# A change to a kernel

A Trainium2 kernel in raw Bass. Each change is traced through the code before it is run; then its result is given, and at the end why.

## The inputs

From the reference program:

~~~python
D_MODEL = 1024
BATCH = 1
SEQ = 512
DEPTH = 1
DEC_BATCH = 8
DEC_SEQ = 1
PAST_LEN = 4096
PAGE_SIZE = 128
CHUNK = 128
A_HEADS = 8
A_HEAD_DIM = D_MODEL // A_HEADS
A_WIDTH = A_HEADS * A_HEAD_DIM
B_HEAD_DIM = 64
B_HEADS = D_MODEL // B_HEAD_DIM
B_WIDTH = B_HEADS * B_HEAD_DIM
W_LORA = 64
A_LORA = 64
G_LORA = 128
SHIFT_WIDTH = 3 * B_WIDTH + W_LORA + A_LORA + G_LORA
OFF_U = 0
OFF_V = A_WIDTH
OFF_SHIFT = 2 * A_WIDTH
OFF_GATE_A = OFF_SHIFT + SHIFT_WIDTH
OFF_GATE_B = OFF_GATE_A + D_MODEL
IN_COLS = OFF_GATE_B + D_MODEL
N_GROUPS = 4
EXPERTS_PER_GROUP = 8
N_EXPERTS = N_GROUPS * EXPERTS_PER_GROUP
TOP_K = 2
D_EXPERT = 256
RMS_EPS = 1e-6
LN_EPS = 1e-5
GN_EPS = 64e-5
kernel_name = 'hybrid_sgu_rwkv7_hmoe_step'
~~~

The reference program's inputs, by name, type and shape:

~~~text
x_prompt: float32 [1, 512, 1024]
x_sample: float32 [8, 1, 1024]
state_wkv: float32 [1, 8, 16, 64, 64]
state_shift: float32 [1, 8, 3328]
norm_mix_w: float32 [1, 1024]
w_in: float32 [1, 1024, 7424]
sgu_ln_w: float32 [1, 8, 128]
sgu_ln_b: float32 [1, 8, 128]
sgu_w_s: float32 [1, 8, 128, 128]
sgu_b: float32 [1, 8, 128]
rwkv_mu: float32 [1, 3328]
w_lora_up: float32 [1, 64, 1024]
w_bias: float32 [1, 1024]
a_lora_up: float32 [1, 64, 1024]
a_bias: float32 [1, 1024]
g_lora_up: float32 [1, 128, 1024]
k_k: float32 [1, 1024]
k_a: float32 [1, 1024]
r_k: float32 [1, 16, 64]
lnx_w: float32 [1, 16, 64]
lnx_b: float32 [1, 16, 64]
proj_a: float32 [1, 1024, 1024]
proj_b: float32 [1, 1024, 1024]
w_out: float32 [1, 1024, 1024]
norm_ffn_w: float32 [1, 1024]
router_group: float32 [1, 1024, 4]
router_group_bias: float32 [1, 4]
router_expert: float32 [1, 1024, 32]
router_expert_bias: float32 [1, 32]
moe_w_gate: float32 [1, 32, 1024, 256]
moe_w_up: float32 [1, 32, 1024, 256]
moe_w_down: float32 [1, 32, 256, 1024]
norm_final_w: float32 [1024]
~~~

## The kernel

This version passes the check below. Parts that the changes do not touch are left out, as marked.

~~~python
import math
from contextlib import ExitStack
import concourse.bass as bass
from concourse import mybir
F32 = mybir.dt.float32
I32 = mybir.dt.int32
ALU = mybir.AluOpType
ACT = mybir.ActivationFunctionType
AX = mybir.AxisListType
P = 128
D = 1024
NK = D // P
# ... lines 13 to 15 left out
TH = T // 2
NT = TP // P
HD = 64
NP = D // P
CH = 64
NC = TP // CH
G = 2
GP = NP // G
LEVELS = (2, 4, 8, 16, 32)
# ... lines 25 to 31 left out
NG = 4
# ... lines 33 to 46 left out
    def __init__(self, eng, sem, base=0):
        self.eng, self.sem, self.n, self.base = eng, sem, 0, base
# ... lines 49 to 64 left out
        step.did(eng.scalar_tensor_tensor(out=t, in0=t, scalar=-0.5, in1=x, op0=ALU.mult, op1=ALU.mult))
        step.wait()
        step.did(eng.scalar_tensor_tensor(out=y, in0=t, scalar=1.5, in1=y, op0=ALU.add, op1=ALU.mult))
# ... lines 68 to 73 left out
    start, rows = VEC[name]
    return m.vecs[:, start:start + rows]
def open_phase(nc):
    ctx, sems = ExitStack(), []
    def sem(name):
        sems.append(nc.alloc_semaphore(name))
        return sems[-1]
    def close():
        nc.clear_and_free_semaphores(sems)
        nc.all_engine_barrier()
    ctx.callback(close)
    return ctx, (lambda n, s, d=F32: ctx.enter_context(nc.sbuf_tensor(n, s, d))), \
        (lambda n, s, d=F32: ctx.enter_context(nc.psum_tensor(n, s, d))), sem
def constants(eng, m, step, s_ident, wide):
    def select(view, op, base, pattern, cm, fill):
        step.wait()
        step.did(eng.affine_select(out=view, in_=view, compare_op=op, fill=fill, base=base,
                                   pattern=pattern, channel_multiplier=cm))
# ... lines 92 to 105 left out
        rows = m.causal[HD * half:HD * (half + 1), :]
# ... lines 107 to 117 left out
    for half in range(2):
        own = slice(HD * half, HD * (half + 1))
# ... lines 120 to 126 left out
    step.did(eng.scalar_tensor_tensor(out=out, in0=diff[:, :], scalar=mu, in1=cols[:, 1:T + 1],
                                      op0=ALU.mult, op1=ALU.add))
    step.wait()
def first_rows(eng, m, pair, own, sem):
    other = slice(HD, P) if own.start == 0 else slice(0, HD)
    which = own.start // HD
    first = m.cum[own, pair, 0:CH]
    then = m.cum[own, pair, 1:CH + 1]
    eng.tensor_tensor(m.bk[own, pair, own], m.br[own, pair, 0:CH], m.pi[own, pair, :], ALU.mult).then_inc(sem, 1)
# ... lines 136 to 141 stand in the diff
            last = eng.matmul(out[:, h, 0:TH], weights[:, k, :], xT[:, k, h * TH:(h + 1) * TH],
                              start=(k == 0), stop=(k == NK - 1))
    return last
def w_cols(w_in, at):
    return w_in[0, :, at].rearrange("(k p) c -> p k c", p=P)
def phase_inputs(nc, m, a):
    ctx, sb, ps, sem = open_phase(nc)
    with ctx:
# ... lines 150 to 165 left out
        rows = m.k_flat[:, 0:P]
        shift_rows = m.k_flat[0:SHIFT_ROWS, P:3 * P].rearrange("r (n c) -> r n c", n=2)
        wide = m.k_flat[:, 3 * P:(4 + len(LEVELS)) * P].rearrange("p (n c) -> p n c", c=P)
        lora_w = m.v_flat[:, 0:2 * NK * P].rearrange("p (n k c) -> p n k c", n=2, c=P)
        ws = m.v_flat[:, 2 * NK * P:(2 * NK + NP) * P].rearrange("p (h s) -> p h s", s=P)
# ... lines 171 to 179 stand in the diff
        (s_step, s_proj, s_cols, s_zw, s_za, s_tw, s_ta, s_ss, s_bo, s_ss_read, s_bo_read, s_kk, s_kk2,
         s_rkk, s_r_used, s_k_used, s_v_used, s_lw_used, s_rate_used, s_ln, s_rn) = \
            (sem("r_" + n) for n in names)
        used = [s_r_used, s_k_used, s_v_used]
        lo, hi = slice(0, HD), slice(HD, P)
        psx = [psp[0][:, 0], psp[0][:, 1], psp[1][:, 0], psp[1][:, 1]]
        psl = [psz, pss]
        psv, pst, psw, ps0 = pss[:, 0], pss[:, 1], psp[0], psz[:, 0, TH:TH + NP]
        s_x = [sem(f"t_x{j}") for j in range(NT + 1)]
        s_vec, s_sq, s_ms, s_rstd, s_scaled, s_xt, s_xe, s_zero, s_table, s_vt, s_ve, s_shift, s_ident, s_const = \
# ... lines 190 to 196 stand in the diff
        s_lp, s_le, s_lstep, s_xs, s_lt = (sem("l_" + n) for n in ("p", "e", "step", "xs", "t"))
        s_ws, s_wm, s_wt, s_we = (sem("w_" + n) for n in ("ws", "wm", "t", "e"))
        def load_vec(eng, name):
            start, n = VEC[name]
            eng.dma_start(rows[start:start + n, :], m.flat[name].rearrange("(r c) -> r c", c=P)).then_inc(s_vec, 16)
        block = ctx.enter_context(nc.Block())
        @block.gpsimd
        def _(eng):
# ... lines 205 to 211 left out
            for pair in range(NP):
                eng.wait_ge(s_ex, pair + 1)
                eng.wait_ge(s_norm_used, pair + 2)
                if pair < NP - 1:
                    first_rows(eng, m, pair, lo, s_first)
                first_rows(eng, m, pair, hi, s_first)
        @block.sync
        def _(eng):
# ... lines 220 to 224 left out
            for n in range(2):
                at = OFF_SHIFT + 3 * D + n * P
                eng.dma_start(lora_w[:, n], w_cols(a["w_in"], slice(at, at + P))).then_inc(s_lora_w[n], 16)
            eng.dma_start(ws[:, :, :], a["sgu_w_s"][0].rearrange("h t s -> t h s")).then_inc(s_ws, 16)
            def load(slot, pair):
                for j in range(3):
                    eng.dma_start(w[:, slot, j], w_cols(a["w_in"], bass.ds(pair * P + (OFF_SHIFT + j * D), P)))\
                       .then_inc(s_w[slot], 16)
                eng.dma_start(lw[0:HD, slot, :], a["w_lora_up"][0, :, bass.ds(pair * P, P)]).then_inc(s_w[slot], 16)
                eng.dma_start(lw[HD:P, slot, :], a["a_lora_up"][0, :, bass.ds(pair * P, P)]).then_inc(s_w[slot], 16)
# ... lines 235 to 241 left out
        def _(eng):
# ... lines 243 to 258 left out
            eng.transpose(psv[:, 0:NVEC], rows[0:NVEC, :], m.ident[0:NVEC, 0:NVEC]).then_inc(s_vt, 1)
# ... lines 260 to 284 left out
            for i in range(NP // 2):
                for h in range(2):
                    def proj(j):
                        n = 3 * h + j
                        eng.wait_ge(s_cols, i * 6 + (n + 1))
                        project(eng, psp[n % 2], w[:, h, j], m.xT).then_inc(s_proj, 1)
                    def low_rank():
                        eng.wait_ge(s_bo_read, i * 2 + h + 1)
                        eng.wait_ge(s_ss_read, i * 2 + h + 1)
                        eng.wait_ge(s_lora, 2)
                        for half in range(2):
                            at = slice(half * TH, (half + 1) * TH)
                            zw = eng.matmul(psz[:, half, 0:TH], lw[lo, h, :], m.lora_in[lo, at], start=True, stop=True)
                            za = eng.matmul(pss[:, half, 0:TH], lw[hi, h, :], m.lora_in[hi, at], start=True, stop=True)
                        zw.then_inc(s_zw, 1)
                        za.then_inc(s_za, 1)
                    def head_sums():
# ... lines 302 to 305 left out
                        for half in range(2):
                            at = slice(half * TH, (half + 1) * TH)
                            for own, other in ((lo, hi), (hi, lo)):
                                ss = eng.matmul(pss[own, half, 0:TH], m.ones[own, 0:HD], kk2[own, at], start=True, stop=True)
                                bo = eng.matmul(psz[own, half, 0:TH], m.ones[other, 0:HD], rkk[other, at], start=True, stop=True)
                        ss.then_inc(s_ss, 1)
                        bo.then_inc(s_bo, 1)
                    eng.wait_ge(s_w[h], i * 80 + 80)
                    proj(0)
                    low_rank()
# ... lines 316 to 321 stand in the diff
            eng.wait_ge(s_zero, 1)
            eng.activation(half[:, :], ms[:, :], ACT.Square).then_inc(s_table, 1)
            for name in VEC_NAMES[0:NVEC_ACT]:
                load_vec(eng, name)
            eng.dma_start(shift_rows[:, :, :], a["state_shift"][0].rearrange("t (c p) -> (t c) p", p=P)
# ... lines 327 to 336 left out
            for j in range(2, NT):
                eng.activation(x_tile[j], x_tile[j], ACT.Copy, scale=rstd[:, j:j + 1]).then_inc(s_scaled_late, 1)
            for n in range(2):
                eng.wait_ge(s_lp, n + 1)
                eng.activation(split(xcols[:, n, 1:T + 1]), halves(psl[n]), ACT.Copy).then_inc(s_le, 1)
                eng.wait_ge(s_xs, n + 1)
                if n == 0:
                    eng.activation(m.lora_in[0:HD, :], xs[0:HD, 0, :], ACT.Tanh).then_inc(s_lora, 1)
                    eng.activation(m.lora_in[HD:P, :], xs[HD:P, 0, :], ACT.Copy).then_inc(s_lora, 1)
                else:
                    eng.activation(m.gate_in[:, :], xs[:, 1, :], ACT.Tanh, scale=0.5).then_inc(s_lt, 1)
            with eng.Fori(0, NP // 2) as i:
                for h in range(2):
                    def copy_cols(j):
                        eng.wait_ge(s_proj, i * 6 + (3 * h + j + 1))
                        eng.wait_ge(used[j], i * 2 + h + 1)
                        eng.activation(split(cols[j][:, 1:T + 1]), halves(psp[(3 * h + j) % 2]), ACT.Copy).then_inc(s_cols, 1)
# ... lines 354 to 360 left out
                    half_tanh(ta, pss, s_za, s_rate_used, 1, s_ta)
                    copy_cols(1)
                    eng.wait_ge(s_kk, i * 2 + h + 1)
                    eng.wait_ge(s_norm_used, i * 2 + h + 1)
# ... lines 365 to 367 left out
                    eng.wait_ge(s_ss_read, i * 2 + h + 2)
# ... lines 369 to 371 left out
                    pair = bass.ds(i * 2 + h, 1)
                    eng.activation(m.pi[:, pair, :], m.cum[:, pair, 1:CH + 1], ACT.Exp, scale=-1.0).then_inc(s_pi, 1)
                    eng.wait_ge(s_pi, i * 2 + h + 1)
                    eng.activation(m.cum[:, pair, 0:CH + 1], m.cum[:, pair, 0:CH + 1], ACT.Exp).then_inc(s_ex, 1)
        @block.vector
        def _(eng):
            def root(first, last):
                at = slice(first, last)
                eng.wait_ge(s_sq, NT + 1 if first else last + 1)
                eng.tensor_scalar(ms[:, at], ms[:, at], 1.0 / D, RMS_EPS, ALU.mult, ALU.add).then_inc(s_ms, 1)
                eng.wait_ge(s_ms, 2 if first else 1)
                rsqrt(eng, Steps(eng, s_rstd, RSQRT_STEPS if first else 0), rstd[:, at], ms[:, at], half[:, at])
# ... lines 384 to 396 left out
            eng.tensor_copy(m.vecs[:, :], psv[:, 0:NVEC]).then_inc(s_ve, 1)
# ... lines 398 to 436 left out
            first = step.n
            for s in used + [s_lw_used, s_rate_used, s_ss_read, s_bo_read, s_norm_used]:
                eng.sem_inc(s, 1)
            with eng.Fori(0, NP // 2) as i:
                body = Steps(eng, s_step, i * RKV_STEPS + first)
                for h in range(2):
                    pair = i * 2 + h
                    def at(t):
                        return t[:, bass.ds(pair, 1), :].rearrange("p a t -> p (a t)")
                    def col(name, add=0):
                        return m.vecs[:, bass.ds(pair + (VEC[name][0] + add), 1)]
                    def shifted(j, out):
                        eng.wait_ge(s_cols, i * 6 + (3 * h + j + 3))
                        prev = m.shift_prev[:, bass.ds(pair + j * NP, 1), :].rearrange("p a t -> p (a t)")
                        shift_mix(eng, body, m, cols[j], out, out, col("rwkv_mu", j * NP), prev)
                        last = m.shift_last[:, :, bass.ds(pair + j * NP, 1)].rearrange("p t a -> p (t a)")
                        eng.tensor_copy(last, cols[j][:, TP:T + 1]).then_inc(used[j], 1)
                    shifted(0, at(m.r))
                    eng.wait_ge(s_tw, pair + 1)
# ... lines 456 to 458 left out
                    eng.tensor_scalar(m.lw_sample[:, bass.ds(pair, 1), :].rearrange("p a t -> p (a t)"), tw[:, TP:T],
# ... lines 460 to 463 left out
                    eng.wait_ge(s_ta, pair + 1)
                    body.did(eng.tensor_scalar(rate[:, :], ta[:, :], -1.0, m.half_bias[:, 2, bass.ds(pair, 1)], ALU.add, ALU.mult))
# ... lines 466 to 470 left out
                    for own, other in ((lo, hi), (hi, lo)):
                        last = eng.scalar_tensor_tensor(out=rkk[other, :], in0=at(m.r)[own], scalar=col("r_k")[own],
                                                        in1=at(m.k)[own], op0=ALU.mult, op1=ALU.mult)
                    last.then_inc(s_rkk, 1)
                    eng.wait_ge(s_kk, pair + 1)
                    eng.scalar_tensor_tensor(out=at(m.br), in0=ta[:, :], scalar=1.0, in1=at(m.kk), op0=ALU.add, op1=ALU.mult)\
                       .then_inc(s_rate_used, 1)
                    eng.wait_ge(s_ss, pair + 1)
                    eng.tensor_scalar(split(norm[:, :]), halves(pss), 1e-24, None, ALU.max).then_inc(s_ss_read, 1)
                    shifted(2, at(m.v))
                    eng.wait_ge(s_bo, pair + 1)
                    eng.tensor_tensor(split(at(m.bonus)), halves(psz), split(at(m.v)), ALU.mult).then_inc(s_bo_read, 1)
                    eng.wait_ge(s_rn, pair + 1)
                    body.did(eng.scalar_tensor_tensor(out=at(m.kk), in0=at(m.kk), scalar=-1.0, in1=norm[:, :],
                                                      op0=ALU.mult, op1=ALU.mult))
                    eng.wait_ge(s_rate_used, pair + 2)
                    eng.scalar_tensor_tensor(out=at(m.br), in0=at(m.br), scalar=0.5, in1=norm[:, :],
                                             op0=ALU.mult, op1=ALU.mult).then_inc(s_norm_used, 1)
# ... lines 489 to 495 stand in the diff
def phase_chunks(nc, m, a):
    ctx, sb, ps, sem = open_phase(nc)
    with ctx:
        pi, L, bk = m.pi, m.L, m.bk
        bkt = sb("ck_bkt", [P, NP, P])
        wv = sb("ck_wv", [P, NP, 2, HD])
# ... lines 502 to 504 left out
        Z = sb("ck_Z", [P, NP, CH])
        V = sb("ck_V", [P, NP, CH])
        rh = sb("ck_rh", [P, NP, HD])
        st = sb("ck_st", [P, NP, HD])
# ... lines 509 to 515 stand in the diff
        def pair_sems(name):
            return [sem(f"k_{name}{g}") for g in range(G)]
        s_eo, s_tb, s_zt, s_w, s_x, s_z, s_rhs, s_u, s_y, s_s = \
            (pair_sems(n) for n in ("eo", "tb", "zt", "w", "x", "z", "rhs", "u", "y", "s"))
        s_mb, s_lk, s_nb, s_bkt, s_v_e, s_x1, s_z1, s_w_e, s_x_e, s_z_e, s_rh_e, s_u_e, s_y_e, s_st, s_s0 = \
            (pair_sems(n) for n in ("mb", "lk", "nb", "bkt", "v_e", "x1", "z1", "w_e", "x_e", "z_e", "rh_e", "u_e",
                                    "y_e", "st", "s0"))
        NL = len(LEVELS)
        block = ctx.enter_context(nc.Block())
        def grp(g):
            return slice(g * GP, (g + 1) * GP)
        def b4(ap):
            return ap[:, 0:GP * P].rearrange("p (n c) -> p n c", c=P)
        def b64(ap, at=0):
            return ap[:, at:at + GP * HD].rearrange("p (n c) -> p n c", c=HD)
        lo, hi = slice(0, HD), slice(HD, P)
        def heads(g):
            for n in range(GP):
                for own, other in ((lo, hi), (hi, lo)):
                    yield n, g * GP + n, own, other
        def tokens(c):
            return slice(c * CH, (c + 1) * CH)
        def running(c, first, last):
            return m.cum[:, :, c * (CH + 1) + first:c * (CH + 1) + last]
        def a_rows(eng, c, rows, which):
            eng.tensor_tensor(L[rows, :, which, 0:CH], m.kk[rows, :, tokens(c)], running(c, 0, CH)[rows], ALU.mult)\
               .then_inc(s_ar, 1)
        def r_rows(eng, c, rows, which):
            eng.tensor_tensor(L[rows, :, which, CH:P], m.r[rows, :, tokens(c)], running(c, 1, CH + 1)[rows], ALU.mult)\
               .then_inc(s_ar, 1)
        def b_k_rows(eng, c, rows):
            at = tokens(c)
            others = hi if rows == lo else lo
            eng.tensor_tensor(bk[rows, :, rows], m.br[rows, :, at], pi[rows, :, :], ALU.mult).then_inc(s_bk, 1)
            eng.tensor_tensor(bk[rows, :, others], m.k[rows, :, at], pi[rows, :, :], ALU.mult).then_inc(s_bk, 1)
        @block.tensor
# ... lines 552 to 569 stand in the diff
                eng.wait_ge(s_mb[g], c + 1)
                for n, p, own, other in heads(g):
                    last = eng.matmul(b64(bank[g][0])[own, n, :], X[own, p, :], m.ident[own, own], start=True, stop=True)
                last.then_inc(s_zt[g], 1)
            def turn_bk_v(c, g):
                b = bank[g]
                if c:
                    eng.wait_ge(s_st[g], c)
                    eng.wait_ge(s_y_e[g], c)
                elif g == 1:
                    eng.wait_ge(s_sh_e, 1)
                    eng.wait_ge(s_sv_e, 1)
                for n in range(GP):
                    p = g * GP + n
                    eng.transpose(b4(b[2])[:, n, :], bk[:, p, :], m.ident[:, :])
                for n, p, own, other in heads(g):
                    last = eng.matmul(b64(b[3])[other, n, :], m.v[own, p, tokens(c)], m.ident[own, own], start=True, stop=True)
                last.then_inc(s_tb[g], 1)
            def level(c, lv):
                for g in range(G):
# ... lines 590 to 592 left out
                    else:
                        eng.wait_ge(s_z_e[g], c * (NL - 1) + lv)
                    for n, p, own, other in heads(g):
                        last = eng.matmul(b64(bank[g][1])[other if lv else own, n, :], nb[own, p, :], Z[own, p, :],
                                          start=True, stop=True)
                    last.then_inc(s_w[g], 1)
                for g in range(G):
                    if lv == 0:
                        eng.wait_ge(s_bkt[g], c + 1)
                        eng.wait_ge(s_v_e[g], c * 2 + 2)
                    else:
                        eng.wait_ge(s_x_e[g], c * NL + lv)
                    eng.wait_ge(s_w_e[g], c * NL + lv + 1)
                    for n, p, own, other in heads(g):
                        at = other if lv else own
                        if lv < NL - 1:
                            new_z = eng.matmul(b64(bank[g][2])[own, n, :], X[at, p, :], V[at, p, :], start=True, stop=True)
                        new_x = eng.matmul(b64(bank[g][3])[other, n, :], V[at, p, :], X[at, p, :], start=True, stop=True)
                    if lv < NL - 1:
                        new_z.then_inc(s_z[g], 1)
                    new_x.then_inc(s_x[g], 1)
            def old_state(c, g):
                b = bank[g]
                eng.wait_ge(s_s0[g], c * 2 + 2)
                for n in range(GP):
                    p = g * GP + n
                    eng.matmul(b64(b[0])[hi, n, :], L[:, p, 0, 0:CH], wv[:, p, 0, :], start=True, stop=True)
                    eng.matmul(b64(b[0])[lo, n, :], L[:, p, 1, 0:CH], wv[:, p, 1, :], start=True, stop=True)
                for n in range(GP):
                    p = g * GP + n
                    eng.matmul(b64(b[0], GP * HD)[lo, n, :], wv[:, p, 0, :], L[:, p, 0, CH:P], start=True, stop=True)
                    last = eng.matmul(b64(b[0], GP * HD)[hi, n, :], wv[:, p, 1, :], L[:, p, 1, CH:P], start=True, stop=True)
                last.then_inc(s_rhs[g], 1)
            def corrected(c, g):
                eng.wait_ge(s_rh_e[g], c * 2 + 2)
                eng.wait_ge(s_x_e[g], c * NL + NL)
                for n, p, own, other in heads(g):
                    last = eng.matmul(b64(bank[g][2])[own, n, :], X[other, p, :], rh[other, p, :], start=True, stop=True)
                last.then_inc(s_u[g], 1)
            def new_state(c, g):
                b = bank[g]
                eng.wait_ge(s_u_e[g], c * 2 + 2)
                for n in range(GP):
                    p = g * GP + n
                    eng.matmul(b64(b[2])[lo, n, :], bkt[:, p, 0:HD], wv[:, p, 0, :], start=True, stop=True)
                    last = eng.matmul(b64(b[2])[hi, n, :], bkt[:, p, HD:P], wv[:, p, 1, :], start=True, stop=True)
                last.then_inc(s_s[g], 1)
                mb = mbs[c % 2]
                for n in range(GP):
                    p = g * GP + n
# ... lines 643 to 654 stand in the diff
                    last = eng.matmul(bank[1][3][rows, n * HD:(n + 1) * HD],
# ... lines 656 to 668 stand in the diff
                for g in range(G):
                    old_state(c, g)
                for lv in range(2, NL):
                    level(c, lv)
                if c + 1 < NC:
                    scores(c + 1, 0)
                for g in range(G):
                    corrected(c, g)
                if c + 1 < NC:
                    scores(c + 1, 1)
                for g in range(G):
                    new_state(c, g)
            for g in range(G):
                eng.wait_ge(s_st[g], NC)
                for n in range(GP):
                    last = eng.transpose(b4(bank[g][2])[0:HD, n, :], st[:, g * GP + n, :], m.ident[:, :])
                last.then_inc(s_fin, 1)
            eng.wait_ge(m.s_uv[0], 32)
            project(eng, m.psv, m.w_uv[:, 0, 0], m.xT).then_inc(m.s_v0, 1)
        @block.scalar
        def _(eng):
            def exponentials(c):
                if c > 1:
                    eng.wait_ge(s_bk, c * 4 - 4)
                eng.activation(pi[:, :, :], running(c, 1, CH + 1), ACT.Exp, scale=-1.0).then_inc(s_pi, 1)
                eng.wait_ge(s_pi, c)
                eng.activation(running(c, 0, CH + 1), running(c, 0, CH + 1), ACT.Exp).then_inc(s_px, 1)
            eng.activation(V[:, 1, :].rearrange("p (b n) -> p b n", b=TS), m.lw_sample[:, :, :].rearrange("p n b -> p b n"),
                           ACT.Exp).then_inc(s_lw, 1)
            for n, t in ((0, m.r), (2, m.k), (3, m.v), (4, m.kk), (5, m.br)):
                eng.activation(V[:, n, :].rearrange("p (b n) -> p b n", b=TS), t[:, :, TP:T].rearrange("p n b -> p b n"),
                               ACT.Copy).then_inc(s_lw, 1)
# ... lines 701 to 706 stand in the diff
            def first_z(c):
# ... lines 708 to 732 stand in the diff
                            eng.wait_ge(s_z[g], c * (NL - 1) + lv + 1)
                            eng.activation(Z[:, grp(g), :], b64(bank[g][2]), ACT.Copy).then_inc(s_z_e[g], 1)
                    for g in range(G):
                        eng.wait_ge(s_x[g], c * NL + lv + 1)
                        eng.activation(X[:, grp(g), :], b64(bank[g][3]), ACT.Copy).then_inc(s_x_e[g], 1)
                    if lv == 0 and c + 1 < NC:
                        exponentials(c + 1)
                    if lv == 1:
                        for g in range(G):
                            eng.wait_ge(s_rhs[g], c + 1)
                            eng.activation(rh[:, grp(g), :], b64(bank[g][0]), ACT.Copy).then_inc(s_rh_e[g], 1)
                            eng.activation(m.r[:, grp(g), tokens(c)], b64(bank[g][0], GP * HD), ACT.Copy).then_inc(s_rh_e[g], 1)
                for g in range(G):
                    eng.wait_ge(s_u[g], c + 1)
                    eng.activation(wv[lo, grp(g), 0, :], b64(bank[g][2])[lo], ACT.Copy).then_inc(s_u_e[g], 1)
            for g in range(G):
                eng.wait_ge(s_fin, g + 1)
                eng.activation(sto[:, grp(g), :], b4(bank[g][2])[0:HD], ACT.Copy).then_inc(s_sto, 1)
# ... lines 751 to 763 stand in the diff
                eng.tensor_copy(wv[hi, grp(g), 1, :], b64(bank[g][2])[hi]).then_inc(s_u_e[g], 1)
            def new_state(c, g):
                eng.wait_ge(s_s[g], c + 1)
                if c:
                    eng.wait_ge(s_s0[g], c * 2 + 2)
                step.did(eng.tensor_tensor(st[:, grp(g), :], b64(bank[g][2]), st[:, grp(g), :], ALU.add))
                step.wait()
                eng.tensor_tensor(st[:, grp(g), :], st[:, grp(g), :],
                                  running(c, CH, CH + 1)[:, grp(g), :].to_broadcast([P, GP, HD]), ALU.mult).then_inc(s_st[g], 1)
                y = m.r[:, grp(g), tokens(c)]
                eng.wait_ge(s_y[g], c + 1)
                eng.wait_ge(s_rh_e[g], c * 2 + 2)
                eng.tensor_tensor(y, b64(bank[g][3]), y, ALU.add).then_inc(s_y_e[g], 1)
            for g in range(G):
                masked_n(0, g)
            for g in range(G):
                masked_k(0, g, hi, 0)
                masked_k(0, g, lo, 1)
            eng.wait_ge(s_zero, 2)
            for c in range(NC):
                eng.wait_ge(s_tb[0], c + 1)
                eng.tensor_copy(wv[hi, grp(0), 0, :], b64(bank[0][3])[hi]).then_inc(s_v_e[0], 1)
                eng.tensor_copy(wv[lo, grp(0), 1, :], b64(bank[0][3])[lo]).then_inc(s_v_e[0], 1)
                for lv in range(NL):
                    if lv == 0 and c == 0:
                        eng.wait_ge(s_sv, 1)
                    for g in range(G):
                        eng.wait_ge(s_w[g], c * NL + lv + 1)
                        eng.tensor_tensor(V[:, grp(g), :], b64(bank[g][1]),
                                          m.levels[:, lv + 1, :].unsqueeze(1).to_broadcast([P, GP, CH]), ALU.mult)\
                           .then_inc(s_w_e[g], 1)
                    if lv == 2 and c + 1 < NC:
# ... lines 796 to 798 left out
                        a_rows(eng, c + 1, lo, 0)
                    if lv == 3 and c + 1 < NC:
                        r_rows(eng, c + 1, lo, 0)
                if c + 1 < NC:
                    masked_n(c + 1, 0)
                    masked_k(c + 1, 0, hi, 0)
                for g in range(G):
                    corrected(c, g)
                if c + 1 < NC:
                    masked_k(c + 1, 0, lo, 1)
                    masked_n(c + 1, 1)
                for g in range(G):
                    new_state(c, g)
                if c + 1 < NC:
                    masked_k(c + 1, 1, hi, 0)
                    masked_k(c + 1, 1, lo, 1)
        @block.gpsimd
        def _(eng):
            def with_diagonal(c, g):
                eng.wait_ge(s_mb[g], c + 1)
                eng.tensor_tensor(nb[:, grp(g), :], mbs[c % 2][:, grp(g), 0:CH],
                                  m.ident2[:, :].unsqueeze(1).to_broadcast([P, GP, CH]), ALU.add).then_inc(s_nb[g], 1)
# ... lines 821 to 823 left out
                eng.tensor_tensor(X[:, grp(g), :], nb[:, grp(g), :],
                                  m.levels[:, 0, :].unsqueeze(1).to_broadcast([P, GP, CH]), ALU.mult).then_inc(s_x1[g], 1)
            eng.memset(st[:, :, :], 0.0).then_inc(s_zero, 1)
            eng.memset(wv[:, :, :, :], 0.0).then_inc(s_zero, 1)
            eng.wait_ge(s_zero, 2)
            for g in range(G):
                eng.sem_inc(s_s0[g], 2)
            for g in range(G):
                with_diagonal(0, g)
            for c in range(NC - 1):
                eng.wait_ge(s_pi, c + 1)
                eng.wait_ge(s_tb[0], c + 1)
                eng.wait_ge(s_tb[1], c + 1)
                for rows in (lo, hi):
# ... lines 838 to 841 left out
                a_rows(eng, c + 1, hi, 1)
                r_rows(eng, c + 1, hi, 1)
                for g in range(G):
                    with_diagonal(c + 1, g)
                eng.wait_ge(s_x1[1], c + 2)
                for g in range(G):
                    eng.wait_ge(s_st[g], c + 1)
                    eng.wait_ge(s_y[g], c + 1)
                    eng.tensor_copy(wv[hi, grp(g), 1, :], st[hi, grp(g), :]).then_inc(s_s0[g], 1)
        @block.sync
        def _(eng):
# ... lines 853 to 860 left out
            eng.wait_ge(s_sto, G)
# ... lines 862 to 864 left out
def phase_gating(nc, m, a):
    ctx, sb, ps, sem = open_phase(nc)
    with ctx:
# ... lines 868 to 882 left out
        psv = m.psv
        psu = ps("uv_psu", [P, 2, 512])
        pst = ps("uv_pst", [P, 512])
        psx = ps("uv_psx", [P, 512])
        psw = ps("uv_psw", [P, 512])
        pss = ps("uv_pss", [P, 512])
# ... lines 889 to 891 left out
        block = ctx.enter_context(nc.Block())
# ... lines 893 to 910 left out
        def _(eng):
            def v_columns(h):
                eng.wait_ge(m.s_uv[h % 2], (h // 2) * 32 + 32)
                eng.wait_ge(s_gv, h + 1)
                project(eng, psv, w[:, h % 2, 0], m.xT).then_inc(s_pv, 1)
# ... lines 916 to 924 left out
            def spatial(h):
                eng.wait_ge(s_vn, h + 1)
                eng.wait_ge(s_ya, h + 1)
                for c in range(NT):
                    eng.matmul(pss[:, c * P:(c + 1) * P], vn[:, c, :], m.wst[:, h, :], start=True, stop=True)
                eng.transpose(psw[:, 0:TS], vn[0:TS, NT, :], m.ident[0:TS, 0:TS]).then_inc(s_sp, 1)
            def first_gate(half):
                for k in range(NK):
                    last = eng.matmul(psv[:, half, 0:TH], m.w_merge[:, 0, 0, k, :], m.xT[:, k, half * TH:(half + 1) * TH],
# ... lines 934 to 948 left out
        def _(eng):
            eng.sem_inc(s_gv, 1)
            eng.sem_inc(s_gu, 1)
            def gelu_v(h):
# ... lines 953 to 956 left out
                eng.activation(split(gv[:, :]), halves(psv), ACT.Gelu_apprx_tanh).then_inc(s_gv, 1)
# ... lines 958 to 965 left out
        def _(eng):
# ... lines 967 to 971 left out
            with eng.Fori(0, NP // 2) as i:
                body = Steps(eng, s_step, i * GATING_STEPS)
                for x in range(2):
# ... lines 975 to 1010 left out
                    body.did(eng.tensor_tensor(gate[:, 0:TP].rearrange("p (c t) -> p c t", t=P),
                                               pss[:, :].rearrange("p (c t) -> p c t", t=P),
# ... lines 1013 to 1020 left out
def load_merge(eng, m, a, n):
    c = slice(n % NP * P, n % NP * P + P)
    gate, proj = (OFF_GA, "proj_a") if n < NP else (OFF_GB, "proj_b")
    eng.dma_start(m.w_merge[:, n % 4, 0], w_cols(a["w_in"], slice(gate + c.start, gate + c.stop))).then_inc(m.s_merge[n % 4], 16)
    eng.dma_start(m.w_merge[:, n % 4, 1], w_cols(a[proj], c)).then_inc(m.s_merge[n % 4], 16)
def phase_merge(nc, m, a):
    ctx, sb, ps, sem = open_phase(nc)
    with ctx:
# ... lines 1029 to 1043 left out
        psg = m.psv
        psp = ps("mg_psp", [P, 2, 512])
        psl = m.psA
        psn = [ps(f"mg_psn{n}", [P, 512]) for n in range(2)]
# ... lines 1048 to 1058 left out
        lo, hi = slice(0, HD), slice(HD, P)
        block = ctx.enter_context(nc.Block())
# ... lines 1061 to 1065 left out
        def _(eng):
            eng.dma_start(gl[:, :], a["g_lora_up"][0]).then_inc(s_gl, 16)
            eng.dma_start(m.gf[:, :], a["norm_ffn_w"].partition_broadcast(P).rearrange("p l d -> p (l d)")).then_inc(m.s_rt, 16)
            for name, cols in (("group", slice(0, NG)), ("expert", slice(NG, NG + NE))):
# ... lines 1070 to 1086 left out
        def _(eng):
# ... lines 1088 to 1093 left out
            for n in range(2 * NP):
# ... lines 1095 to 1106 left out
                if n == 5:
                    eng.wait_ge(s_ys, 1)
                    for rows in (lo, hi):
# ... lines 1110 to 1120 left out
                project(eng, psp, w[:, n % 4, 1], m.ya if n < NP else m.r).then_inc(s_pp, 1)
# ... lines 1122 to 1137 left out
        def _(eng):
            for n in range(2 * NP):
# ... lines 1140 to 1150 left out
                for p in pairs(n):
                    eng.wait_ge(s_l, p + 1)
                    eng.activation(split(og[:, p, :]), halves(psl), ACT.Copy).then_inc(s_og, 1)
# ... lines 1154 to 1169 left out
        def _(eng):
# ... lines 1171 to 1201 left out
            for n in range(2 * NP):
# ... lines 1203 to 1228 left out
                if n < NP:
                    eng.tensor_tensor(split(m.mg[:, n, :]), halves(psp), split(g[:, :]), ALU.mult).then_inc(s_mg, 1)
                else:
                    eng.tensor_tensor(split(t[:, :]), halves(psp), split(g[:, :]), ALU.mult).then_inc(s_mg, 1)
# ... lines 1233 to 1267 left out
def phase_tail(nc, m, a):
    ctx, sb, ps, sem = open_phase(nc)
    NTT = NT + 1
    NL = NG + NE
    with ctx:
# ... lines 1273 to 1283 left out
        logits = sb("ro_logits", [P, NTT, NL])
# ... lines 1285 to 1314 left out
        psB = m.psv
        psT = ps("tl_psT", [P, 2, 512])
        psC = ps("tl_psC", [P, 2, 512])
# ... lines 1318 to 1355 left out
        (s_w, s_o, s_os, s_lo, s_x2, s_sq, s_ms, s_xn, s_t1, s_t2, s_ts, s_te, s_te2, s_tes, s_r, s_lg, s_rts, s_zero,
         s_step) = (sem("o_" + n) for n in ("w", "o", "os", "lo", "x2", "sq", "ms", "xn", "t1", "t2", "ts", "te", "te2",
# ... lines 1358 to 1367 left out
        s_fx, s_diag, s_fp, s_fs, s_fsq, s_fo, s_out = \
            (sem("f_" + n) for n in ("x", "diag", "p", "s", "sq", "o", "out"))
# ... lines 1370 to 1374 left out
        halves_of = (slice(0, CAP), slice(CAP, P))
        final = (NT, 0, 1, 2, 3)
        code = ctx.enter_context(nc.Block())
# ... lines 1378 to 1439 left out
        def _(eng):
# ... lines 1441 to 1447 left out
            for t in (oh, rk, top, logits, member, pg):
                eng.memset(t[tuple([slice(None)] * len(t.shape))], 0.0).then_inc(s_io, 1)
# ... lines 1450 to 1491 left out
        def _(eng):
# ... lines 1493 to 1527 left out
            def scores(j):
                if j < NT:
                    eng.wait_ge(s_te, j + 1)
                    eng.wait_ge(s_te2, j + 1)
                else:
                    eng.wait_ge(s_tes, 1)
                for k in range(NK):
                    last = eng.matmul(psr[0:size[j], j * NL:(j + 1) * NL], xnT[:, j % 2, k, :] if j < NT else xnTs[:, k, :],
                                      m.rt[:, k, :], start=(k == 0), stop=(k == NK - 1))
                return last
# ... lines 1538 to 1565 left out
            scores(0)
            scores(NT).then_inc(s_r, 1)
# ... lines 1568 to 1571 left out
            scores(1)
# ... lines 1573 to 1576 left out
            scores(2).then_inc(s_r, 1)
# ... lines 1578 to 1588 left out
            scores(3).then_inc(s_r, 1)
# ... lines 1590 to 1689 left out
        def _(eng):
# ... lines 1691 to 1701 left out
            def evacuate(j, half, s_from, s_to):
# ... lines 1703 to 1705 left out
                eng.activation(xnT[:, j % 2, 4 * half:4 * half + 4, :], psT[:, half, :].rearrange("p (k t) -> p k t", t=P),
                               ACT.Copy).then_inc(s_to, 1)
# ... lines 1708 to 1730 left out
            def rows(at):
                eng.activation(xgT[:, at, 0:4, :], psT[:, 0, :].rearrange("p (k s) -> p k s", s=P), ACT.Copy).then_inc(s_xgT, 1)
            def silu(out, scale):
                eng.activation(sg[:, out, :], psg[out][:, 0:P], ACT.Silu, scale=scale).then_inc(s_sg, 1)
            def hidden(out):
                eng.activation(hT[:, out, :, :], psh[:, 0:P].rearrange("p (k s) -> p k s", s=CAP), ACT.Copy).then_inc(s_hte, 1)
# ... lines 1737 to 1777 left out
        def _(eng):
# ... lines 1779 to 1799 left out
            def stats(first, last):
                cols = slice(first, last)
# ... lines 1802 to 1809 left out
            def choose(group):
                first, count = at[group[0]], len(group)
                here = slice(first, first + count)
                lg = logits[:, here, :]
                for j in group:
                    n = size[j]
                    eng.scalar_tensor_tensor(out=logits[0:n, at[j], :], in0=psr[0:n, j * NL:(j + 1) * NL],
# ... lines 1817 to 1819 left out
                eng.wait_ge(s_lg, first + count)
                w32, b4, b32, most = trial[:, 0:count, :], q4[:, 0:count, :], marks[:, 0:count, :], mx[:, 0:count]
# ... lines 1822 to 1832 left out
                pick(lg[:, :, 0:NG], pg[:, here], pr[:, NE - NG:NE], b4, NG, b4, ALU.is_lt)
                by_group = lambda ap: ap.rearrange("p t (g e) -> p t g e", g=NG)
                for n in range(count):
                    step.did(eng.scalar_tensor_tensor(
                        out=w32[:, n, :].rearrange("p (g e) -> p g e", g=NG), in0=b4[:, n, :].unsqueeze(2).to_broadcast([P, NG, EG]),
                        scalar=-3e38, in1=lg[:, n, NG:NL].rearrange("p (g e) -> p g e", g=NG), op0=ALU.mult, op1=ALU.add))
# ... lines 1839 to 1846 left out
                for i in range(first, first + count):
                    step.did(eng.tensor_scalar(at_list[:, i, :, NE:2 * NE], oh[:, :, i, :], rstd[:, i:i + 1], None, ALU.mult))
            def place(first, last):
                count = last - first
                there = slice(first, last)
# ... lines 1852 to 1856 left out
                for i in range(first, last):
# ... lines 1858 to 1864 left out
            eng.tensor_tensor(m.rt[:, :, :], m.rt[:, :, :], vec(m, "norm_ffn_w").unsqueeze(2).to_broadcast([P, NK, NL]),
# ... lines 1866 to 2029 left out
            def root(first, last):
                cols = slice(first, last)
# ... lines 2032 to 2054 left out
def build(nc, a):
# ... lines 2056 to 2061 left out
    def scope(side="left"):
        ctx = ExitStack()
        return ctx, lambda name, shape, dt=F32: ctx.enter_context(nc.sbuf_tensor(name, shape, dt, side=side))
    whole, sb = scope()
    with whole:
# ... lines 2067 to 2072 stand in the diff
        m.s_low0 = whole.enter_context(nc.semaphore("s_low0"))
        m.s_wkv = whole.enter_context(nc.semaphore("s_wkv"))
        m.s_rt = whole.enter_context(nc.semaphore("s_rt"))
        m.s_w_out = whole.enter_context(nc.semaphore("s_w_out"))
        m.s_gate_up = [whole.enter_context(nc.semaphore(f"s_gate_up{x}")) for x in range(SLOTS)]
        m.s_down = [whole.enter_context(nc.semaphore(f"s_down{x}")) for x in range(SLOTS)]
# ... lines 2079 to 2089 left out
        with mixer:
# ... lines 2091 to 2103 left out
            with rwkv:
                m.k_flat, m.kk_flat, m.br_flat, m.v_flat = (sb(n + "_all", [P, NP * T]) for n in ("k", "kk", "br", "v"))
                m.k, m.kk, m.br, m.v = (t.rearrange("p (n t) -> p n t", t=T)
                                        for t in (m.k_flat, m.kk_flat, m.br_flat, m.v_flat))
                m.cum = spare.rearrange("p (n c) -> p n c", n=NP)
# ... lines 2109 to 2120 stand in the diff
            phase_gating(nc, m, a)
            early.close()
            merged, right = scope("right")
            m.mg_flat = right("mg", [P, NP * T])
            m.mg = m.mg_flat.rearrange("p (n t) -> p n t", t=T)
# ... lines 2126 to 2130 left out
            m.psA = across.enter_context(nc.psum_tensor("tl_psA", [P, 2, 512], F32))
            phase_merge(nc, m, a)
        late, sb = scope()
        with late:
# ... lines 2135 to 2139 left out
            merged.close()
            across.close()
# ... lines 2142 to 2155 left out
~~~

## The check

Each version is built for the chip and then run in the instruction-level simulator with its race detector on. The run must end, and the outputs must be finite and agree with the reference within bounds. A version can fail by a data race, a semaphore race, a deadlock, NaN or inf, wrong values, a read of memory that it has not written, or a refusal by the build. The simulator fills memory that was never written with NaN and refuses most reads of bytes that still belong to an earlier tile.

## Change 1, to the kernel above

~~~diff
--- before.py
+++ after.py
@@ -136,6 +136,14 @@
     eng.tensor_tensor(m.bk[own, pair, other], m.k[own, pair, 0:CH], m.pi[own, pair, :], ALU.mult).then_inc(sem, 1)
     eng.tensor_tensor(m.L[own, pair, which, 0:CH], m.kk[own, pair, 0:CH], first, ALU.mult).then_inc(sem, 1)
     eng.tensor_tensor(m.L[own, pair, which, CH:P], m.r[own, pair, 0:CH], then, ALU.mult).then_inc(sem, 1)
+def pair_scores(eng, m, banks, pair):
+    n, lo, hi = pair % GP, slice(0, HD), slice(HD, P)
+    one, other = (b[:, n * P:(n + 1) * P] for b in banks)
+    for rows, which in ((lo, 0), (hi, 1)):
+        eng.matmul(one[rows, :], m.bk[rows, pair, rows], m.L[rows, pair, which, :], start=True, stop=True)
+    for rows, others, which in ((lo, hi, 0), (hi, lo, 1)):
+        last = eng.matmul(other[others, :], m.bk[rows, pair, others], m.L[rows, pair, which, :], start=True, stop=True)
+    return last
 def project(eng, out, weights, xT):
     for h in range(2):
         for k in range(NK):
@@ -171,9 +179,9 @@
         xs = m.br_flat[:, 0:2 * T].rearrange("p (n t) -> p n t", n=2)
         xcols = m.br_flat[:, 2 * T:4 * T + 2].rearrange("p (n t) -> p n t", n=2)
         xdiff = m.br_flat[:, 4 * T + 2:5 * T + 2]
-        psp = [ps(f"rk_ps{n}", [P, 2, 512]) for n in range(2)]
+        psp = [m.psv, ps("rk_ps1", [P, 2, 512])]
         psz = ps("rk_psz", [P, 2, 512])
-        pss = ps("rk_pss", [P, 2, 512])
+        pss = m.ps1
         s_w = [sem("r_w0"), sem("r_w1")]
         names = ("step", "proj", "cols", "zw", "za", "tw", "ta", "ss", "bo", "ss_read", "bo_read",
                  "kk", "kk2", "rkk", "r_used", "k_used", "v_used", "lw_used", "rate_used", "ln", "rn")
@@ -190,7 +198,7 @@
             (sem("t_" + n) for n in ("vec", "sq", "ms", "rstd", "scaled", "xt", "xe", "zero", "table", "vt", "ve", "shift",
                                      "ident", "const"))
         s_scaled_late = sem("t_scaled_late")
-        s_pi, s_ex, s_norm_used, s_first = (sem("f_" + n) for n in ("pi", "ex", "norm_used", "first"))
+        s_pi, s_ex, s_norm_used, s_first, s_last = (sem("f_" + n) for n in ("pi", "ex", "norm_used", "first", "last"))
         turn_order = (0, 1, NT, 2, 3)
         s_lora = sem("l_in")
         s_lora_w = [sem("l_w0"), sem("l_w1")]
@@ -316,6 +324,16 @@
                     proj(1)
                     proj(2)
                     head_sums()
+            eng.wait_ge(s_cols, 3 * NP + 1)
+            eng.wait_ge(s_first, 8 * GP)
+            for pair in range(GP):
+                last = pair_scores(eng, m, (m.psv[:, 0], m.psv[:, 1]), pair)
+            last.then_inc(m.s_scored, 1)
+            eng.wait_ge(s_ss_read, NP + 1)
+            eng.wait_ge(s_first, 8 * (NP - 1))
+            for pair in range(GP, NP - 1):
+                last = pair_scores(eng, m, (m.ps1[:, 0], m.ps1[:, 1]), pair)
+            last.then_inc(m.s_scored, 1)
         @block.scalar
         def _(eng):
             eng.sem_inc(s_cols, 2)
@@ -489,7 +507,7 @@
                 assert body.n == RKV_STEPS, body.n
             eng.wait_ge(s_ex, NP)
             eng.wait_ge(s_norm_used, NP + 1)
-            first_rows(eng, m, NP - 1, lo, s_first)
+            first_rows(eng, m, NP - 1, lo, s_last)
 def load_uv(eng, m, a, slot, h):
     for n, off in enumerate((OFF_V, 0)):
         eng.dma_start(m.w_uv[:, slot, n], w_cols(a["w_in"], slice(h * P + off, h * P + off + P))).then_inc(m.s_uv[slot], 16)
@@ -509,7 +527,7 @@
         sh = m.lora_in[0:3 * NSH, 0:3 * P].rearrange("r (n c) -> r n c", n=3)
         sto = m.kk_flat[0:HD, 0:NP * P].rearrange("i (n c) -> i n c", c=P)
         bank = [[m.psv[:, 0], m.psv[:, 1], ps("ck_b02", [P, 512]), ps("ck_b03", [P, 512])],
-                [ps(f"ck_b1{n}", [P, 512]) for n in range(4)]]
+                [m.ps1[:, 0], m.ps1[:, 1], ps("ck_b12", [P, 512]), ps("ck_b13", [P, 512])]]
         s_step, s_zero, s_px, s_pi, s_ar, s_bk, s_fin, s_sto, s_out = \
             (sem("k_" + n) for n in ("step", "zero", "px", "pi", "ar", "bk", "fin", "sto", "out"))
         s_lw, s_sv, s_sh, s_sv_e, s_sh_e = (sem("k_" + n) for n in ("lw", "sv", "sh", "sv_e", "sh_e"))
@@ -552,18 +570,12 @@
         def _(eng):
             def scores(c, g):
                 b = bank[g]
-                if c:
-                    eng.wait_ge(s_ar, c * 4)
-                    eng.wait_ge(s_bk, c * 4)
-                    eng.wait_ge(s_rh_e[g], 2 * c)
-                    eng.wait_ge(s_w_e[g], c * NL)
-                for n in range(GP):
-                    p = g * GP + n
-                    for rows, which in ((lo, 0), (hi, 1)):
-                        eng.matmul(b4(b[0])[rows, n, :], bk[rows, p, rows], L[rows, p, which, :], start=True, stop=True)
-                    for rows, others, which in ((lo, hi, 0), (hi, lo, 1)):
-                        last = eng.matmul(b4(b[1])[others, n, :], bk[rows, p, others], L[rows, p, which, :],
-                                          start=True, stop=True)
+                eng.wait_ge(s_ar, c * 4)
+                eng.wait_ge(s_bk, c * 4)
+                eng.wait_ge(s_rh_e[g], 2 * c)
+                eng.wait_ge(s_w_e[g], c * NL)
+                for p in range(g * GP, (g + 1) * GP):
+                    last = pair_scores(eng, m, b[0:2], p)
                 last.then_inc(s_eo[g], 1)
             def turn_x(c, g):
                 eng.wait_ge(s_x1[g], c + 1)
@@ -643,12 +655,12 @@
                     eng.matmul(b64(b[3])[lo, n, :], wv[lo, p, 0, :], mb[lo, p, CH:P], start=True, stop=True)
                     last = eng.matmul(b64(b[3])[hi, n, :], wv[hi, p, 1, :], mb[hi, p, CH:P], start=True, stop=True)
                 last.then_inc(s_y[g], 1)
+            pair_scores(eng, m, bank[1][0:2], NP - 1).then_inc(s_eo[1], 1)
             for n in range(3):
                 last = eng.transpose(bank[1][2][0:3 * NSH, n * P:(n + 1) * P],
                                      m.shift_last[:, 3 * n:3 * n + 3, :].rearrange("p t c -> p (t c)"), m.ident[:, :])
             last.then_inc(s_sh, 1)
-            scores(0, 0)
-            scores(0, 1)
+            turn_bk_v(0, 0)
             eng.wait_ge(s_lw, 6)
             for n in range(6):
                 for rows in (lo, hi):
@@ -656,13 +668,10 @@
                                       V[rows, n, :], m.ident[rows, rows], start=True, stop=True)
             last.then_inc(s_sv, 1)
             for c in range(NC):
-                if c == 0:
-                    for g in range(G):
-                        turn_bk_v(c, g)
                 for g in range(G):
                     turn_x(c, g)
-                if c:
-                    for g in range(G):
+                for g in range(G):
+                    if c or g:
                         turn_bk_v(c, g)
                 level(c, 0)
                 level(c, 1)
@@ -701,6 +710,8 @@
             eng.wait_ge(s_sh, 1)
             eng.activation(sh[:, :, :], bank[1][2][0:3 * NSH, 0:3 * P].rearrange("r (n c) -> r n c", n=3), ACT.Copy)\
                .then_inc(s_sh_e, 1)
+            eng.wait_ge(s_tb[0], 1)
+            eng.activation(bkt[:, grp(0), :], b4(bank[0][2]), ACT.Copy).then_inc(s_bkt[0], 1)
             eng.wait_ge(s_sv, 1)
             eng.activation(m.sv[:, :, :], bank[1][3][:, 0:6 * HD].rearrange("p (n j) -> p n j", n=6), ACT.Copy)\
                .then_inc(s_sv_e, 1)
@@ -708,25 +719,24 @@
                 for g in range(G):
                     eng.wait_ge(s_zt[g], c + 1)
                     eng.activation(Z[:, grp(g), :], b64(bank[g][0]), ACT.Copy).then_inc(s_z1[g], 1)
-            def turned(c):
-                for g in range(G):
-                    b = bank[g]
-                    eng.wait_ge(s_tb[g], c + 1)
-                    eng.activation(bkt[:, grp(g), :], b4(b[2]), ACT.Copy).then_inc(s_bkt[g], 1)
-                    if g == 1:
-                        eng.activation(wv[hi, grp(g), 0, :], b64(b[3])[hi], ACT.Copy).then_inc(s_v_e[g], 1)
-                        eng.activation(wv[lo, grp(g), 1, :], b64(b[3])[lo], ACT.Copy).then_inc(s_v_e[g], 1)
+            def turned(c, g):
+                b = bank[g]
+                eng.wait_ge(s_tb[g], c + 1)
+                eng.activation(bkt[:, grp(g), :], b4(b[2]), ACT.Copy).then_inc(s_bkt[g], 1)
+                if g == 1:
+                    eng.activation(wv[hi, grp(g), 0, :], b64(b[3])[hi], ACT.Copy).then_inc(s_v_e[g], 1)
+                    eng.activation(wv[lo, grp(g), 1, :], b64(b[3])[lo], ACT.Copy).then_inc(s_v_e[g], 1)
             eng.wait_ge(s_zero, 2)
             for c in range(NC):
-                if c == 0:
-                    turned(c)
                 first_z(c)
                 if c:
                     for g in range(G):
                         eng.wait_ge(s_st[g], c)
                         eng.wait_ge(s_y[g], c)
                         eng.activation(wv[lo, grp(g), 0, :], st[lo, grp(g), :], ACT.Copy).then_inc(s_s0[g], 1)
-                    turned(c)
+                for g in range(G):
+                    if c or g:
+                        turned(c, g)
                 for lv in range(NL):
                     if lv < NL - 1:
                         for g in range(G):
@@ -751,13 +761,18 @@
         @block.vector
         def _(eng):
             step = Steps(eng, s_step)
+            def scored(c, g):
+                if c == 0:
+                    eng.wait_ge(m.s_scored, g + 1)
+                if c or g:
+                    eng.wait_ge(s_eo[g], c + g)
             def masked_n(c, g):
-                eng.wait_ge(s_eo[g], c + 1)
+                scored(c, g)
                 eng.tensor_tensor(mbs[c % 2][:, grp(g), :], b4(bank[g][0]),
                                   m.causal[:, :].unsqueeze(1).to_broadcast([P, GP, P]), ALU.mult).then_inc(s_mb[g], 1)
             def masked_k(c, g, rows, which):
                 mask = m.causal[:, :].unsqueeze(1).to_broadcast([P, GP, P])
-                eng.wait_ge(s_eo[g], c + 1)
+                scored(c, g)
                 eng.tensor_tensor(L[rows, grp(g), which, :], b4(bank[g][1])[rows], mask[rows], ALU.mult).then_inc(s_lk[g], 1)
             def corrected(c, g):
                 eng.wait_ge(s_u[g], c + 1)
@@ -2067,6 +2082,7 @@
         m.s_merge = [whole.enter_context(nc.semaphore(f"s_merge{x}")) for x in range(4)]
         m.s_uv = [whole.enter_context(nc.semaphore(f"s_uv{x}")) for x in range(2)]
         m.s_S = whole.enter_context(nc.semaphore("s_S"))
+        m.s_scored = whole.enter_context(nc.semaphore("s_scored"))
         m.s_v0 = whole.enter_context(nc.semaphore("s_v0"))
         m.s_gate0 = whole.enter_context(nc.semaphore("s_gate0"))
         m.s_w_hi = whole.enter_context(nc.semaphore("s_w_hi"))
@@ -2109,12 +2125,14 @@
                 m.pi = sb("ck_pi", [P, NP, CH])
                 m.L = sb("ck_L", [P, NP, 2, P])
                 m.bk = sb("ck_bk", [P, NP, P])
+                across, banks = ExitStack(), ExitStack()
+                m.psv = across.enter_context(nc.psum_tensor("psv", [P, 2, 512], F32))
+                m.ps1 = banks.enter_context(nc.psum_tensor("ps1", [P, 2, 512], F32))
                 phase_inputs(nc, m, a)
                 early, right = scope("right")
                 m.w_uv = right("w_uv", [P, 2, 2, NK, P])
-                across = ExitStack()
-                m.psv = across.enter_context(nc.psum_tensor("psv", [P, 2, 512], F32))
                 phase_chunks(nc, m, a)
+                banks.close()
             m.ya = mixer.enter_context(nc.sbuf_tensor("ya", [P, NP, T], F32))
             m.S = spare[:, 0:HD * HD].rearrange("p (i j) -> p i j", j=HD)
             m.w_merge = mixer.enter_context(nc.sbuf_tensor("w_merge", [P, 4, 2, NK, P], F32))
~~~

### Trace

1. Hunks in order.
- New `pair_scores`: four matmuls from `m.bk`, `m.L` into columns `n*P` of two banks.
- `psp[0]` becomes `m.psv`; `pss` becomes `m.ps1`.
- New semaphore `s_last`.
- TensorE tail of `phase_inputs`: scores for pairs 0-3 into `m.psv`, pairs 4-6 into `m.ps1`; waits on `s_cols`, `s_first`, `s_ss_read`; increments `m.s_scored`.
- VectorE's last `first_rows` counts on `s_last`.
- `bank[1][0:2]` becomes `m.ps1`.
- `scores` calls `pair_scores`, its waits unconditional.
- TensorE prologue of `phase_chunks`: pair 7 scores, `turn_bk_v(0, 0)` early, `scores(0, 0)` and `scores(0, 1)` removed.
- Chunk 0 loop: `turn_bk_v(0, 1)` after `turn_x`.
- ScalarE: early `bkt` copy of group 0; `turned` per group, after `first_z`.
- VectorE: `scored` replaces the `s_eo` wait.
- `build`: `m.s_scored`; `m.psv` and `m.ps1` allocated before `phase_inputs`.

2. PSUM count. `phase_inputs`: `psv` 2, `ps1` 2, `rk_ps1` 2, `rk_psz` 2 make 8 banks, as before. `phase_chunks`: 2 + 2 + four single banks make 8. `ps1` is allocated after `psv` and freed first; `phase_gating` then holds 2 + 2 + 4 = 8. Space fits.

3. `pair_scores` against the old loop: `b[:, n*P:(n+1)*P]` equals `b4(b)[:, n, :]`, with NP = 8, GP = 4, n = pair % 4. Operands are the same SBUF slices, outputs PSUM. `start=True` clears bits, not data, according to the Trainium skill, "PSUM — Partial Sum Buffer", so pair 7 written later at columns 384:512 leaves pairs 4-6 intact.

4. Is `psp[0]` read out before the tail overwrites it? `s_cols` starts at 2 (`eng.sem_inc(s_cols, 2)`); the earlier `s_cols` waits are consistent with that: `shifted` needs `i*6 + 3h + j + 3`. The 24 copies bring it to 26. Projection index n = 3h + j uses `psp[n % 2]`; the last trip (i = 3) has global copies 19-24, with copy 23 (n = 4) out of `psp[0]` and copy 24 (n = 5) out of `psp[1]`. The wait `3 * NP + 1` = 25 means 23 copies done, all ScalarE in order. That covers `psp[0]`. Closed.

5. `s_first` counts. GpSimd gives 4 per `first_rows`: pairs 0-6 give 8 each, pair 7 gives 4. Value 32 is pairs 0-3, 56 is pairs 0-6. VectorE's four now go to `s_last`, so only GpSimd feeds `s_first`, and 56 cannot be filled by pair 7's lo rows. Deadlock? GpSimd needs `s_ex` and `s_norm_used` for pair 6, which depend on TensorE work already issued before the tail. No cycle.

6. Is `pss` free for pairs 4-6? `s_ss_read` starts at 1 and gains one per pair at the `norm` max; 9 means pair 7's read is done. ScalarE's `half_tanh(ta, pss, ...)` for pair 7 precedes: VectorE waits `s_ta` at pair + 1 before that max. The last TensorE writes in `head_sums` are consumed by the same read. The prologue uses of `psv, pst = pss[:, 0], pss[:, 1]` are local names and finish before the loop. Closed by `eng.wait_ge(s_ss_read, NP + 1)`.

7. Phase boundary. `close` clears the phase's semaphores and runs `all_engine_barrier`. `s_last` is incremented and never waited; `s_first` had the same VectorE increments and now gains waits at 32 and 56, with four later increments up to 60, all issued inside the block before the close. `m.s_scored` outlives the phase, and VectorE waits on it at 1 and 2, which orders the tail matmuls before the masked reads. Pair 7's `bk` and `L` rows, written by VectorE and GpSimd in the previous phase, are read after the barrier, just where `scores(0, 1)` read them without waits.

8. `s_eo` counts. `s_eo[0]`: increments only from `scores(c, 0)` for c ≥ 1, value c; `scored` waits c + 0. `s_eo[1]`: pair 7 gives 1, `scores(c, 1)` gives c + 1; the wait is c + 1. c = 0, g = 1 waits `s_scored` 2 and `s_eo[1]` 1. c = 7 waits 7 and 8. They match.

9. A hidden order lost: `masked_k(0, g, ...)` overwrites `L[rows, grp(g), which]`, which the scores read. Group 0: reads of pairs 0-3 finish at `s_scored` 1. Group 1: `s_eo[1]` covers pair 7, `s_scored` 2 pairs 4-6. Pair 7 reads only group 1's `L`. No overlap remains open.

10. Early `turn_bk_v(0, 0)`: writes `bank[0][2]`, `bank[0][3]`, fresh banks, reading `bk` and `m.v`; the c = 0, g = 0 call has no waits in either version. ScalarE copies `bank[0][2]` after `s_tb[0]` 1; VectorE copies `bank[0][3]` after `s_tb[0]` c + 1 and `s_zero` 2. The new `bkt` copy precedes ScalarE's `s_zero` wait, but the memsets touch only `st` and `wv`. `s_bkt[0]` gets 1 here, then one per chunk from c = 1, so c + 1 at chunk c. `level` waits `s_bkt[g]` c + 1 before rewriting banks 2. Its ScalarE neighbours read `bank[1][2]` and `bank[1][3]`, other banks.

11. Chunk 0 order. TensorE: pair 7, shift transposes, `turn_bk_v(0,0)`, wait `s_lw`, sample matmuls, `turn_x(0,0)`, `turn_x(0,1)`, `turn_bk_v(0,1)` waiting `s_sh_e`, `s_sv_e`. ScalarE: `s_lw` increments, `sh`, `bkt`, `sv`, `first_z(0)` on `s_zt`, `turned(0,1)` on `s_tb[1]`. Every wait is fed by an earlier step of the other engine. `turn_x` waits `s_x1` from GpSimd, which needs `s_mb` only; the lines 821-823 before the `X` write are left out. GpSimd's `s_tb` waits come after both `with_diagonal(0, g)`. No cycle in the printed lines.

12. `turn_x(0, g)` writes `bank[g][0]` after `s_mb[g]`, the masked read of that bank. `first_z(0)` now precedes `turned`; it writes `Z`, which the prologue does not read (`V` is the staging tile). The first write of `V` by VectorE waits `s_sv`. GpSimd rewrites `bk` for chunk 1 only after `s_tb[0]` and `s_tb[1]`, and `turn_bk_v(0,1)` follows pair 7's matmuls; matmuls complete in program order according to the Trainium skill, "TensorE: Matmul & The Clock Gate". `level(0, 0)` writes `bank[g][1]`; its lv = 0 waits stand in left-out lines, unchanged. `exponentials(1)` rewrites `pi`, which the scores do not read.

13. Memory identity: the scores cross the phase in `m.psv` and `m.ps1`, tensors alive across both phases. All 512 columns of both banks are written: lo and hi rows in each, pairs 0-3 and 4-7. No unwritten byte is read.

14. Forecast. No fault follows from the printed lines. The riskiest new access is the tail write into `m.psv` while ScalarE may still be copying projections; `eng.wait_ge(s_cols, 3 * NP + 1)` closes it exactly, the one outstanding copy being from `psp[1]`. The version should pass.

Verdict before the run: it passes the check (chance of passing: 85 in 100).

### Result

The version passed the check. It also gave the right result on a Trainium2 chip.

## Why change 1 passed

A near version failed with a semaphore race:

~~~text
SemaphoreRace: DVE (I-1697) increments semaphore 175:f_first from 56 to 57 and is not ordered after PE (I-988)'s wait for it >= 36, which can be met by Pool (I-150) (incremented it to 1), Pool (I-151) (incremented it to 2), Pool (I-152) (incremented it to 3), Pool (I-153) (incremented it to 4), Pool (I-154) (incremented it to 5), Pool (I-155) (incremented it to 6), Pool (I-156) (incremented it to 7), Pool (I-157) (incremented it to 8), Pool (I-160) (incremented it to 9), Pool (I-161) (incremented it to 10), Pool (I-162) (incremented it to 11), Pool (I-163) (incremented it to 12), Pool (I-164) (incremented it to 13), Pool (I-165) (incremented it to 14), Pool (I-166) (incremented it to 15), Po [cut]
~~~

From that version to this one:

~~~diff
--- before.py
+++ after.py
@@ -199,5 +199,5 @@
                                      "ident", "const"))
         s_scaled_late = sem("t_scaled_late")
-        s_pi, s_ex, s_norm_used, s_first = (sem("f_" + n) for n in ("pi", "ex", "norm_used", "first"))
+        s_pi, s_ex, s_norm_used, s_first, s_last = (sem("f_" + n) for n in ("pi", "ex", "norm_used", "first", "last"))
         turn_order = (0, 1, NT, 2, 3)
         s_lora = sem("l_in")
@@ -326,10 +326,10 @@
                     head_sums()
             eng.wait_ge(s_cols, 3 * NP + 1)
-            eng.wait_ge(s_first, 8 * GP + 4)
+            eng.wait_ge(s_first, 8 * GP)
             for pair in range(GP):
                 last = pair_scores(eng, m, (m.psv[:, 0], m.psv[:, 1]), pair)
             last.then_inc(m.s_scored, 1)
             eng.wait_ge(s_ss_read, NP + 1)
-            eng.wait_ge(s_first, 8 * (NP - 1) + 4)
+            eng.wait_ge(s_first, 8 * (NP - 1))
             for pair in range(GP, NP - 1):
                 last = pair_scores(eng, m, (m.ps1[:, 0], m.ps1[:, 1]), pair)
@@ -508,5 +508,5 @@
             eng.wait_ge(s_ex, NP)
             eng.wait_ge(s_norm_used, NP + 1)
-            first_rows(eng, m, NP - 1, lo, s_first)
+            first_rows(eng, m, NP - 1, lo, s_last)
 def load_uv(eng, m, a, slot, h):
     for n, off in enumerate((OFF_V, 0)):
~~~

The weak point is `s_first`, which gates TensorE's new reads of `m.bk` and `m.L` in `pair_scores`. In the printed code before the change nothing waited on it, so GpSimd and VectorE could share it. The phase barrier ordered the reads.

The near version kept both producers and padded the waits to `8 * GP + 4` = 36 and `8 * (NP - 1) + 4` = 60. The message names DVE (I-1697) raising `f_first` from 56 to 57, unordered with PE (I-988)'s wait for 36. That increment is likely the first of VectorE's four in `first_rows` for pair 7. The deciding rule is this: with increments of 1, as here, an increment that a wait did not count must be ordered after that wait or after the increments that the wait counted. The padding still left at least 32 and 56 GpSimd increments, so harm on a chip is not shown (not run).

`first_rows(eng, m, NP - 1, lo, s_last)` removes the second producer. GpSimd then counts 8 per pair for pairs 0 to 6, so 32 means pairs 0 to 3 and 56 means pairs 0 to 6. Pair 7 is scored only after the barrier.

The banks are free by `eng.wait_ge(s_cols, 3 * NP + 1)` (25: 2 plus 23 copies, the last read of `psp[0]`) and `eng.wait_ge(s_ss_read, NP + 1)`.

The trace in hindsight. Step 5 decided it: "only GpSimd feeds `s_first`", with 32 and 56 recounted correctly. Step 9 is false in its premise. `masked_k(0, g, hi, 0)` and `masked_k(0, g, lo, 1)` write `L[hi, grp(g), 0]` and `L[lo, grp(g), 1]`, while `pair_scores` reads only `m.L[lo, pair, 0]` and `m.L[hi, pair, 1]`. No order on `L` was lost there; the waits in `scored` guard the masked reads of the score banks. Step 14 ranked the `m.psv` write as the riskiest access, while the near version's run points to the shared `s_first`.

Step 11 ("needs `s_mb` only") rested on the left-out lines before the `X` write. Step 12 rested on the left-out first-level waits before `bank[g][1]` is rewritten. Step 8's "c = 7" assumed NC = 8 from an unprinted `TP`. The pass settles the doubts of steps 11 and 12 for the checker: no deadlock and no race. The chip run gave the right result.

To carry over. When a change adds a wait on a semaphore that was only incremented before, list every engine that increments it. If all the increments are 1 and a second engine's increments that the wait does not count are ordered neither after the wait nor after the increments that it counts, a padded threshold does not satisfy the race check.
